# A change to a kernel

A Trainium2 kernel in Tile for eight cores. Each change is traced through the code before it is run; then its result is given, and at the end why.

## The inputs

From the reference program:

~~~python
D_MODEL = 1024
BATCH = 1
SEQ = 512
DEPTH = 1
DEC_BATCH = 1
DEC_SEQ = 1024
PAST_LEN = 128
N_FOURIER_GROUPS = 4
FOURIER_GROUP_DIM = 128
FOURIER_WIDTH = N_FOURIER_GROUPS * FOURIER_GROUP_DIM
N_RET_HEADS = 8
RET_QK_DIM = 64
RET_V_DIM = 128
RET_QK_WIDTH = N_RET_HEADS * RET_QK_DIM
RET_V_WIDTH = N_RET_HEADS * RET_V_DIM
CHUNK = 128
ROPE_THETA = 10000.0
D_FF = 2816
CONV_WIDTH = 3
NORM_EPS = 1e-6
GN_EPS = 1e-5
IN_SPLITS = [FOURIER_WIDTH, RET_QK_WIDTH, RET_QK_WIDTH, RET_V_WIDTH, RET_V_WIDTH, D_MODEL, D_MODEL]
IN_WIDTH = sum(IN_SPLITS)
kernel_name = "hybrid_fnet_retention_convglu_encoder"
_drawn_inputs = setup_float32
def setup_float32(seed: int = 0) -> dict:
    key = jax.random.key(0)
    ks = jax.random.split(key, 16)
    f32 = jnp.float32
    gamma0 = 1.0 - 2.0 ** (-5.0 - np.arange(N_RET_HEADS, dtype=np.float32))
    logit0 = jnp.asarray(np.log(gamma0 / (1.0 - gamma0)).astype(np.float32))
    decay_logit = logit0[None, None, :] + 0.05 * jax.random.normal(ks[7], (DEPTH, 2, N_RET_HEADS), f32)
    return {
        "x_prompt": jax.random.normal(ks[0], (BATCH, SEQ, D_MODEL), f32),
        "x_sample": jax.random.normal(ks[1], (DEC_BATCH, DEC_SEQ, D_MODEL), f32),
        "norm1_g": 1.0 + 0.02 * jax.random.normal(ks[2], (DEPTH, D_MODEL), f32),
        "w_in": jax.random.normal(ks[3], (DEPTH, D_MODEL, IN_WIDTH), f32) * D_MODEL ** -0.5,
        "w_four_proj": jax.random.normal(ks[4], (DEPTH, FOURIER_WIDTH, D_MODEL), f32) * FOURIER_WIDTH ** -0.5,
        "w_ret_proj": jax.random.normal(ks[5], (DEPTH, RET_V_WIDTH, D_MODEL), f32) * RET_V_WIDTH ** -0.5,
        "w_out": jax.random.normal(ks[6], (DEPTH, D_MODEL, D_MODEL), f32) * D_MODEL ** -0.5,
        "ret_decay_logit": decay_logit,
        "norm2_g": 1.0 + 0.02 * jax.random.normal(ks[8], (DEPTH, D_MODEL), f32),
        "w_up": jax.random.normal(ks[9], (DEPTH, D_MODEL, 2 * D_FF), f32) * D_MODEL ** -0.5,
        "conv_w": jax.random.normal(ks[10], (DEPTH, CONV_WIDTH, D_FF), f32) * CONV_WIDTH ** -0.5,
        "conv_b": 0.01 * jax.random.normal(ks[11], (DEPTH, D_FF), f32),
        "w_down": jax.random.normal(ks[12], (DEPTH, D_FF, D_MODEL), f32) * D_FF ** -0.5,
        "final_norm_g": 1.0 + 0.02 * jax.random.normal(ks[13], (D_MODEL,), f32),
    }
def setup_float32(seed=0):
    import zlib
    import numpy as np
    out = dict(_drawn_inputs(seed))
    spreads = {}
    factors = {'norm1_g': 3.409, 'norm2_g': 4.077, 'conv_b': 23.395, 'final_norm_g': 7.509}
    for name, (base, spread) in spreads.items():
        noise = np.random.default_rng([zlib.crc32(name.encode()), seed]).standard_normal(out[name].shape)
        drawn = base * np.exp(spread * noise) if base else spread * noise
        out[name] = __import__('jax').numpy.asarray(drawn.astype(out[name].dtype))
    for name, factor in factors.items():
        out[name] = (out[name] * factor).astype(out[name].dtype)
    return out
def setup_inputs():
    return {k: jnp.asarray(v).astype(jnp.bfloat16) for k, v in setup_float32(0).items()}
~~~

## The kernel

This version passes the check below. Parts that the changes do not touch are left out, as marked.

~~~python
import math
import ml_dtypes
import numpy as np
import concourse.bass as bass
import concourse.tile as tile
from concourse import mybir
from concourse.libnrt import (
    PhysicalAddress,
    get_dma_mask_from_physical,
    logical_to_physical_core_id,
)
BF = mybir.dt.bfloat16
F32 = mybir.dt.float32
I32 = mybir.dt.int32
AF = mybir.ActivationFunctionType
OP = mybir.AluOpType
AX = mybir.AxisListType
NCOL = 1542
# ... lines 19 to 22 left out
def _tables():
# ... lines 24 to 28 left out
    rope = np.concatenate([cq, cq, c, c, -sq, sq, -s, s], axis=1)
    t["rope"] = rope.reshape(8, 128, 256).transpose(1, 0, 2).astype(ml_dtypes.bfloat16)
    def seq(n):
        a = 2 * np.pi * ((np.arange(n)[:, None] * np.arange(n)[None, :]) % n) / n
        k = n // 128
        tab = np.stack([np.cos(a), -np.sin(a)], 0).reshape(2, k, 128, n)
        return tab.transpose(2, 0, 1, 3).astype(ml_dtypes.bfloat16)
    t["fs"] = seq(512)
    t["fp"] = seq(256)
    p1 = 2 * np.pi * np.arange(512) / 1024
    p2 = 2 * np.pi * np.arange(256) / 512
    tw = np.concatenate(
        [np.cos(p1).reshape(4, 128), np.cos(p2).reshape(2, 128), np.sin(p1).reshape(4, 128), np.sin(p2).reshape(2, 128)], 0
    )
    t["tw"] = tw.T.astype(np.float32)
    a = 2 * np.pi * ((np.arange(128)[:, None] * np.arange(128)[None, :]) % 128) / 128
    cc, ss = np.cos(a) / math.sqrt(128), np.sin(a) / math.sqrt(128)
    t["ch"] = np.concatenate(
        [cc[:, :64], ss[:, :64], cc[:, 64:], ss[:, 64:]], 1
    ).astype(ml_dtypes.bfloat16)
# ... lines 49 to 56 stand in the diff
    taken = 0
    out = {}
    order = sorted(range(8), key=lambda r: bin(get_dma_mask_from_physical(src_phys, dst_phys[r])).count("1"))
    for r in order:
        free = get_dma_mask_from_physical(src_phys, dst_phys[r]) & ~taken
        es = [e for e in range(16) if free >> e & 1][:2]
        assert len(es) == 2
        m = sum(1 << e for e in es)
# ... lines 65 to 67 left out
def kernel(tc: tile.TileContext, ins: dict, outs: list) -> None:
    nc = tc.nc
    tabs = {k: nc.inline_tensor(v, name="tab_" + k) for k, v in _tables().items()}
    x_p, x_s = ins["x_prompt"], ins["x_sample"]
    w_in = ins["w_in"]
    pid = nc.partition_id()
# ... lines 74 to 76 left out
    ):
        A1, A2, BB, CC = 0, 49408, 49408 + 90112, 49408 + 90112 + 49152
        cnt = [0]
        def at(off, shape, dt, name):
            return big.tile(shape, dt, name=name, offset=off)
        class Bump:
            def __init__(self, off, end):
                self.off, self.end = off, end
            def __call__(self, shape, dt, name):
                n = int(np.prod(shape[1:])) * mybir.dt.size(dt)
                n = (n + 31) // 32 * 32
                t = at(self.off, shape, dt, name)
                self.off += n
                assert self.off <= self.end, (name, self.off, self.end)
                return t
        def mm(shape=(128, 512)):
            cnt[0] += 1
            return ps.tile(list(shape), F32, name=f"mm{cnt[0]}", tag="mm", bufs=5)
        def tr():
            cnt[0] += 1
            return ps.tile([128, 8, 128], BF, name=f"tr{cnt[0]}", tag="tr", bufs=3)
        c = Bump(CC, CC + 24128)
        ident = c([128, 128], BF, "ident")
        ones = c([128, 128], BF, "ones")
        vecs = c([128, 128], F32, "vecs")
        xo = c([128, 8, 196], BF, "xo")
        uo = c([128, 8, 196], BF, "uo")
        sgr = c([128, 8, 196], BF, "sgr")
        ta = c([128, 8, 196], BF, "ta")
# ... lines 106 to 113 stand in the diff
        o_raw = a.off
        wf = a([128, 8, 128], BF, "wf")
        wqk = a([128, 8, 128], BF, "wqk")
        wv = a([128, 8, 128], BF, "wv")
        qq = at(o_raw, [128, 12, 128], BF, "qq")
        zk = at(o_raw + 3072, [128, 12, 128], BF, "zk")
# ... lines 120 to 148 stand in the diff
        rbuf = a([128, NCOL], BF, "rbuf")
        wg = [at(BB + 8192 * i, [128, 8, 512], BF, f"wg{i}") for i in range(6)]
        wfour = at(A1 + 24672, [128, 4, 1024], BF, "wfour")
        wret = at(A1 + 24672 + 8192, [128, 8, 1024], BF, "wret")
        wout = at(A1, [128, 8, 1024], BF, "wout")
        sc = nc.scalar
        sy = nc.sync
# ... lines 156 to 197 stand in the diff
            y0 = ti.bitcast(F32)
            src = y0
            for _ in range(2):
                ve.tensor_tensor(out=t, in0=src, in1=src, op=OP.mult)
# ... lines 202 to 262 stand in the diff
            for k in range(8):
                pe.transpose(p[:, k, :], xt[t][:, 128 * k : 128 * (k + 1)], ident[:])
            sc.activation(out=sqs[:], in_=xt[t][:], func=AF.Square, accum_out=ssq[:, t : t + 1])
            ve.tensor_copy(out=xT[:, :, coff[t] : coff[t] + 128], in_=p[:])
        def rst(lo, hi):
# ... lines 268 to 274 stand in the diff
                pe.matmul(
                    p[:, 0:384], lhsT=xT[:, k, coff[t] : coff[t] + 128], rhs=wall[:, k, :], start=k == 0, stop=k == 7
                )
            sc.activation(out=proj[:, t, :], in_=p[:, 0:384], func=AF.Copy, scale=rstd[:, t : t + 1])
        rcnt = [0]
        def ropes(t0, c0):
            a_, b_ = rtmp[2 * (rcnt[0] % 2)], rtmp[2 * (rcnt[0] % 2) + 1]
            rcnt[0] += 1
            src = proj[:, t0 : t0 + 4, 128:256]
            ve.tensor_tensor(out=a_[:], in0=src, in1=rope[:, c0 : c0 + 4, 0:128], op=OP.mult)
            s5 = proj[:, t0 : t0 + 4, 128:256].rearrange("p t (a h d) -> p t a h d", a=2, h=2)
            r5 = rope[:, c0 : c0 + 4, 128:256].rearrange("p t (a h d) -> p t a h d", a=2, h=2)
            b5 = b_[:].rearrange("p t (a h d) -> p t a h d", a=2, h=2)
# ... lines 288 to 299 stand in the diff
            p = tr()
            for i in range(4):
# ... lines 302 to 316 stand in the diff
            )
        def ret_states(t0, n):
            kvs = []
            for g in range(n // 4):
                p = mm()
                for i in range(4):
                    t = t0 + 4 * g + i
                    pe.matmul(p[:, 128 * i : 128 * (i + 1)], lhsT=kfb[:, t, :], rhs=proj[:, t, 256:384], start=True, stop=True)
                kvs.append(p)
            def kv(i, lo):
                return kvs[i // 4][lo : lo + 64, 128 * (i % 4) : 128 * (i % 4 + 1)]
            for i in range(n - 1):
                ve.scalar_tensor_tensor(
                    out=S[0:64, t0 + i + 1, :], in0=S[0:64, t0 + i, :], scalar=g128[0:64], in1=kv(i, 0), op0=OP.mult, op1=OP.add
                )
                b = n - 1 - i
                ve.scalar_tensor_tensor(
                    out=S[64:128, t0 + b - 1, :], in0=S[64:128, t0 + b, :], scalar=g128[64:128], in1=kv(b, 64),
                    op0=OP.mult, op1=OP.add,
                )
            sc.activation(out=Sb[:, t0 : t0 + n, :], in_=S[:, t0 : t0 + n, :], func=AF.Copy)
        ocnt = [0]
        def ret_out(t0):
            u = ocnt[0] % 2
            ocnt[0] += 1
            o = mm()
            for i in range(4):
                t = t0 + i
                sl = o[:, 128 * i : 128 * (i + 1)]
                pe.matmul(sl, lhsT=sT[:, t, :], rhs=proj[:, t, 256:384], start=True, stop=False)
# ... lines 347 to 363 stand in the diff
            f0 = proj[:, t0 : t0 + h, 0:128]
            f1 = proj[:, t0 + h : t0 + n, 0:128]
            lc, ls = lhsC[:, l0 : l0 + h, :], lhsS[:, l0 : l0 + h, :]
            ve.tensor_tensor(out=lc[:, :, 0:64], in0=f0[:, :, 0:64], in1=f1[:, :, 0:64], op=OP.add)
            ve.tensor_tensor(out=ls[:, :, 0:64], in0=f0[:, :, 64:128], in1=f1[:, :, 64:128], op=OP.add)
            o, m1, m2 = (ftm[:, i, 0:h, :] for i in range(3))
            gp.tensor_tensor(out=o, in0=f0, in1=f1, op=OP.subtract)
            ve.tensor_tensor(out=m1, in0=o, in1=tw[:, l0 : l0 + h].unsqueeze(2).to_broadcast([128, h, 128]), op=OP.mult)
            ve.tensor_tensor(out=m2, in0=o, in1=tw[:, 6 + l0 : 6 + l0 + h].unsqueeze(2).to_broadcast([128, h, 128]), op=OP.mult)
            ve.tensor_tensor(out=lc[:, :, 64:128], in0=m1[:, :, 0:64], in1=m2[:, :, 64:128], op=OP.subtract)
            ve.tensor_tensor(out=ls[:, :, 64:128], in0=m2[:, :, 0:64], in1=m1[:, :, 64:128], op=OP.add)
            p = mm()
            N = 64 * n
            for k in range(h):
                pe.matmul(p[:, 0:N], lhsT=lc[:, k, :], rhs=tab[:, 0, k, :], start=k == 0, stop=False)
                pe.matmul(p[:, 0:N], lhsT=ls[:, k, :], rhs=tab[:, 1, k, :], start=False, stop=k == h - 1)
            yv = ybuf[:, s0 : s0 + 2 * N].rearrange("p (m two) -> p m two", two=2)
# ... lines 381 to 412 stand in the diff
            for arm in tc.SwitchCoreId([mybir.EngineType.Pool], n=256):
                h = arm.logical % 8
                base = arm.logical - h
                phys = [logical_to_physical_core_id(base + r, node_id_4=arm.node_id_4, trn_type="TRN2") for r in range(8)]
                masks = _a2a_masks(arm.pa.phys, phys)
                trs = []
                for r in range(8):
                    pa = PhysicalAddress.from_phys(phys[r])
                    def dst(ap):
                        return bass.Dst(ap, rid=pa.rid, pnc=pa.pnc, write_sem=cc.sems[0].sem)
                    hp = 64 * (h % 2)
                    ps0, ss0 = PB - 1 + 64 * r, SB - 1 + 128 * r
                    trs.append(
                        bass.RemoteDMATransfer(
                            dma_engine_mask=masks[r],
                            pieces=[
                                ([ybuf[:, ps0 : ps0 + 66]], [dst(yrecv[hp : hp + 64, h // 2, 0:66])]),
                                ([ybuf[:, ss0 : ss0 + 130]], [dst(yrecv[hp : hp + 64, h // 2, 66:196])]),
                                ([rbuf[:, ps0 : ps0 + 66]], [dst(rrecv[:, h, 0:66])]),
                                ([rbuf[:, ss0 : ss0 + 130]], [dst(rrecv[:, h, 66:196])]),
                            ],
                            alu_op=bass.HOSTGEN_ALU_COPY,
                        )
# ... lines 436 to 459 stand in the diff
                mt = m + e
                for k in range(8):
                    pe.matmul(
                        p[:, 196 * e : 196 * (e + 1)], lhsT=wg[mt // 4][:, k, 128 * (mt % 4) : 128 * (mt % 4 + 1)],
                        rhs=uo[:, k, :], start=k == 0, stop=k == 7,
                    )
            dst_t = (sgr, ta, tb)[m // 8]
            j = m % 8
            p3 = p[:, 0:392].rearrange("p (e n) -> p e n", e=2)
            sc.activation(out=dst_t[:, j : j + 2, :], in_=p3, func=AF.Tanh, scale=0.5)
            if m < 8:
# ... lines 471 to 481 stand in the diff
                pe.matmul(p[:, 0:196], lhsT=wfour[:, k, 128 * m : 128 * (m + 1)], rhs=yrecv[:, k, :], start=k == 0, stop=k == 3)
            for k in range(8):
                pe.matmul(p[:, 196:392], lhsT=wret[:, k, 128 * m : 128 * (m + 1)], rhs=rrecv[:, k, :], start=k == 0, stop=k == 7)
            ve.scalar_tensor_tensor(out=ta[:, m, :], in0=ta[:, m, :], scalar=1.0, in1=p[:, 0:196], op0=OP.add, op1=OP.mult)
# ... lines 486 to 503 stand in the diff
            g = at(A2 + 8192 * i, [128, 8, 256], BF, f"wug{i}")
            v = at(A2 + 8192 * i + 4096, [128, 8, 256], BF, f"wuv{i}")
            sy.dma_start(out=g[:], in_=wu_k[:, :, 256 * i : 256 * (i + 1)])
            sy.dma_start(out=v[:], in_=wu_k[:, :, 2816 + 256 * i : 2816 + 256 * (i + 1)])
            wu.append((g, v))
        wd = []
        wd_k = ins["w_down"][0].rearrange("(k p) n -> p k n", p=128)
        for i in range(11):
            d = at(A1 + 4096 * i, [128, 2, 1024], BF, f"wd{i}")
# ... lines 513 to 532 stand in the diff
            for k in range(8):
# ... lines 534 to 599 stand in the diff
~~~

## The check

Each version is built for the chip and then run in the instruction-level simulator with its race detector on. The run must end, and the outputs must be finite and agree with the reference within bounds. A version can fail by a data race, a semaphore race, a deadlock, NaN or inf, wrong values, a read of memory that it has not written, or a refusal by the build. The simulator fills memory that was never written with NaN and refuses most reads of bytes that still belong to an earlier tile. Tile gives a tile its slot at its first write; tiles of one tag take their slots in the order in which the code first writes them, while other ready work may be reordered; a deadlock over slots is found when the kernel is built.

## Change 1, to the kernel above

~~~diff
--- before.py
+++ after.py
@@ -49,8 +49,9 @@
     j = np.arange(128)[:, None].astype(np.float64)
     i = np.arange(128)[None, :].astype(np.float64)
     eq = np.where(j < 64, i + 1, 128 - i)
-    pos = np.concatenate([eq, np.maximum(i - j, 0), np.maximum(j - i, 0), 127 - j, j], 1)
+    pos = np.concatenate([eq, np.maximum(i - j, 0), np.maximum(j - i, 0), 127 - j, j, t.pop("tw")], 1)
     t["pos"] = pos.astype(np.float32)
+    t["pair"] = (np.equal.outer(np.arange(128) % 64, np.arange(128) % 64) / 1024).astype(np.float32)
     t["id"] = np.eye(128).astype(ml_dtypes.bfloat16)
     return t
 def _a2a_masks(src_phys, dst_phys):
@@ -106,8 +107,10 @@
         tb = c([128, 8, 196], BF, "tb")
         yrecv = c([128, 4, 196], BF, "yrecv")
         rrecv = c([128, 8, 196], BF, "rrecv")
-        fing = c([128, 1024], BF, "fing")
-        small = c([128, 64], F32, "small")
+        fing = c([128, 512], BF, "fing")
+        small = c([128, 128], F32, "small")
+        pair = c([128, 128], F32, "pair")
+        lgb = c([128, 2], BF, "lgb")
         xT = at(A1, [128, 8, NCOL], BF, "xT")
         xt = [at(A1 + 24672 + 2048 * i, [128, 1024], BF, f"xt{i}") for i in range(12)]
         a = Bump(A2, A2 + 90112)
@@ -120,29 +123,32 @@
         o_t = a.off
         wfT = a([128, 8, 128], BF, "wfT")
         vrows = a([128, 128], BF, "vrows")
+        vrows1 = a([128, 128], BF, "vrows1")
         chn = a([128, 128], BF, "chn")
         kfb = a([128, 12, 128], BF, "kfb")
         wall = a([128, 8, 384], BF, "wall")
         fsT = a([128, 2, 4, 512], BF, "fsT")
         fpT = a([128, 2, 2, 256], BF, "fpT")
-        tw = a([128, 12], F32, "tw")
         lhsC = a([128, 6, 128], BF, "lhsC")
         lhsS = a([128, 6, 128], BF, "lhsS")
         ftm = a([128, 3, 4, 128], BF, "ftm")
         rope = a([128, 8, 256], BF, "rope")
         rtmp = [a([128, 4, 128], BF, f"rtmp{i}") for i in range(4)]
-        pos = a([128, 386], F32, "pos")
+        pos = a([128, 398], F32, "pos")
+        tw = pos[:, 386:398]
+        own_r = a([128, 3, 196], F32, "own_r")
+        own_i = a([128, 196], F32, "own_i")
+        dtm = a([128, 128], F32, "dtm")
         qdec = a([128, 128], BF, "qdec")
         dmat = a([128, 128], BF, "dmat")
         proj = a([128, 12, 384], BF, "proj")
-        qqT = a([128, 12, 128], BF, "qqT")
-        zkT = a([128, 12, 128], BF, "zkT")
+        qkT = a([128, 3, 8, 128], BF, "qkT")
         qfbT = a([128, 12, 128], BF, "qfbT")
         sT = a([128, 12, 128], BF, "sT")
         S = a([128, 12, 128], F32, "S")
         Sb = a([128, 12, 128], BF, "Sb")
         o_osq = a.off
-        osq = [a([128, 4, 128], F32, f"osq{i}") for i in range(2)]
+        osq = [a([128, 4, 128], BF, f"osq{i}") for i in range(2)]
         sqs = at(o_osq, [128, 1024], BF, "sqs")
         rtok = [a([128, 4, 128], BF, f"rtok{i}") for i in range(2)]
         ybuf = a([64, NCOL], BF, "ybuf")
@@ -156,42 +162,45 @@
         ve = nc.vector
         gp = nc.gpsimd
         pe = nc.tensor
-        sy.dma_start(out=ident[:], in_=tabs["id"][:, :])
-        for i in range(8):
-            sy.dma_start(out=xt[i][:], in_=x_s[0, 128 * i : 128 * (i + 1), :])
-        for i in range(4):
-            sy.dma_start(out=xt[8 + i][:], in_=x_p[0, 128 * i : 128 * (i + 1), :])
+        w_k = w_in[0].rearrange("(k p) n -> p k n", p=128)
+        ve.memset(vrows1[:], 0.0)
+        ve.memset(ones[:], 1.0)
         ve.memset(vrows[:], 0.0)
-        sc.dma_start(out=vrows[0:8, :], in_=ins["norm1_g"][0].rearrange("(k p) -> k p", p=128))
-        sc.dma_start(out=vrows[8:16, :], in_=ins["norm2_g"][0].rearrange("(k p) -> k p", p=128))
-        sc.dma_start(out=vrows[16:82, :], in_=ins["conv_w"][0].flatten().rearrange("(k p) -> k p", p=128))
-        sc.dma_start(out=vrows[82:104, :], in_=ins["conv_b"][0].rearrange("(k p) -> k p", p=128))
-        w_k = w_in[0].rearrange("(k p) n -> p k n", p=128)
+        sc.dma_start(out=vrows1[0:8, :], in_=ins["norm1_g"][0].rearrange("(k p) -> k p", p=128))
+        sc.dma_start(out=lgb[:], in_=ins["ret_decay_logit"][0].rearrange("a b -> b a").to_broadcast([128, 2]))
         sc.dma_start(out=wf[:], in_=w_k[:, :, bass.ds((pid // 2) * 128, 128)])
         sc.dma_start(out=wqk[:, :, 0:64], in_=w_k[:, :, bass.ds(pid * 64 + 512, 64)])
         sc.dma_start(out=wqk[:, :, 64:128], in_=w_k[:, :, bass.ds(pid * 64 + 1024, 64)])
         sc.dma_start(out=wv[:], in_=w_k[:, :, bass.ds(pid * 128 + 1536, 128)])
-        sc.dma_start(out=chn[:], in_=tabs["ch"][:, bass.ds((pid % 2) * 128, 128)])
-        lgx = small[:, 0:2]
-        lgb = at(CC + 24064, [128, 2], BF, "lgb")
-        sc.dma_start(out=lgb[:], in_=ins["ret_decay_logit"][0].rearrange("a b -> b a").to_broadcast([128, 2]))
-        sc.dma_start(out=pos[:], in_=tabs["pos"][:, :])
-        sc.dma_start(out=rope[:], in_=tabs["rope"][:, :, :])
-        sc.dma_start(out=tw[:], in_=tabs["tw"][:, :])
-        sc.dma_start(out=fsT[:], in_=tabs["fs"][:, :, :, :])
-        sc.dma_start(out=fpT[:], in_=tabs["fp"][:, :, :, :])
-        sc.dma_start(out=fing[:], in_=ins["final_norm_g"].rearrange("(o n) -> o n", o=1).to_broadcast([128, 1024]))
-        ve.memset(ones[:], 1.0)
-        gp.memset(zk[:], 0.0)
+        sy.dma_start(out=ident[:], in_=tabs["id"][:, :])
+        for i in range(3):
+            sy.dma_start(out=xt[i][:], in_=x_s[0, 128 * i : 128 * (i + 1), :])
+        sy.dma_start(out=chn[:], in_=tabs["ch"][:, bass.ds((pid % 2) * 128, 128)])
+        for i in range(3, 5):
+            sy.dma_start(out=xt[i][:], in_=x_s[0, 128 * i : 128 * (i + 1), :])
+        sy.dma_start(out=pos[:], in_=tabs["pos"][:, :])
+        for i in range(5, 8):
+            sy.dma_start(out=xt[i][:], in_=x_s[0, 128 * i : 128 * (i + 1), :])
+        sy.dma_start(out=rope[:], in_=tabs["rope"][:, :, :])
+        for i in range(4):
+            sy.dma_start(out=xt[8 + i][:], in_=x_p[0, 128 * i : 128 * (i + 1), :])
+        sy.dma_start(out=wg[0][:], in_=w_k[:, :, 2560:3072])
+        sy.dma_start(out=fsT[:], in_=tabs["fs"][:, :, :, :])
+        sy.dma_start(out=wg[1][:], in_=w_k[:, :, 3072:3584])
+        sy.dma_start(out=fpT[:], in_=tabs["fp"][:, :, :, :])
+        sy.dma_start(out=vrows[8:16, :], in_=ins["norm2_g"][0].rearrange("(k p) -> k p", p=128))
+        sy.dma_start(out=vrows[16:82, :], in_=ins["conv_w"][0].flatten().rearrange("(k p) -> k p", p=128))
+        sy.dma_start(out=vrows[82:104, :], in_=ins["conv_b"][0].rearrange("(k p) -> k p", p=128))
+        for i in range(2, 6):
+            sy.dma_start(out=wg[i][:], in_=w_k[:, :, 2560 + 512 * i : 2560 + 512 * (i + 1)])
+        sy.dma_start(out=wfour[:], in_=ins["w_four_proj"][0].rearrange("(k p) n -> p k n", p=128))
+        sy.dma_start(out=wret[:], in_=ins["w_ret_proj"][0].rearrange("(k p) n -> p k n", p=128))
+        sy.dma_start(out=wout[:], in_=ins["w_out"][0].rearrange("(k p) n -> p k n", p=128))
         gp.memset(S[:], 0.0)
         for lo, hi in ((0, 2), (514, 516), (1540, 1542)):
             gp.memset(xT[:, :, lo:hi], 0.0)
             gp.memset(ybuf[:, lo:hi], 0.0)
             gp.memset(rbuf[:, lo:hi], 0.0)
-        for i in range(6):
-            sy.dma_start(out=wg[i][:], in_=w_k[:, :, 2560 + 512 * i : 2560 + 512 * (i + 1)])
-        sy.dma_start(out=wfour[:], in_=ins["w_four_proj"][0].rearrange("(k p) n -> p k n", p=128))
-        sy.dma_start(out=wret[:], in_=ins["w_ret_proj"][0].rearrange("(k p) n -> p k n", p=128))
         ncount = [0]
         def newton(y, v, t, ti):
             ve.tensor_scalar(out=ti, in0=v.bitcast(I32), scalar1=-0.5, scalar2=float(0x5F3759DF), op0=OP.mult, op1=OP.add)
@@ -202,61 +211,71 @@
                 ve.scalar_tensor_tensor(out=t, in0=t, scalar=-0.5, in1=v, op0=OP.mult, op1=OP.mult)
                 ve.scalar_tensor_tensor(out=y, in0=t, scalar=1.5, in1=src, op0=OP.add, op1=OP.mult)
                 src = y
-        vp = tr()
-        pe.transpose(vp[:, 0, :], vrows[:], ident[:])
-        ve.tensor_copy(out=vecs[:], in_=vp[:, 0, :])
-        g1 = vecs[:, 0:8]
+        g1 = vecs[:, 104:112]
         g2 = vecs[:, 8:16]
+        lgx = small[:, 0:2]
+        lab = small[:, 2:4]
+        lg = small[:, 4:6]
+        lgq = small[:, 6:7]
+        kd = small[:, 7:9]
+        g128 = small[:, 9:10]
         ve.tensor_copy(out=lgx, in_=lgb[:])
-        lab = small[:, 2:4]
         ve.tensor_scalar(out=lab, in0=lgx, scalar1=-1.0, scalar2=None, op0=OP.mult)
         ve.tensor_tensor(out=lab, in0=lab, in1=lgx, op=OP.min)
         sc.activation(out=lab, in_=lab, func=AF.Exp)
         sc.activation(out=lab, in_=lab, func=AF.Ln, bias=1.0)
-        lg = small[:, 4:6]
         ve.scalar_tensor_tensor(out=lg, in0=lgx, scalar=0.0, in1=lab, op0=OP.min, op1=OP.subtract)
-        lgq = small[:, 6:7]
         ve.tensor_copy(out=lgq[0:64], in_=lg[0:64, 0:1])
         ve.tensor_copy(out=lgq[64:128], in_=lg[64:128, 1:2])
-        dtm = at(o_osq + 2048, [128, 128], F32, "dtm")
-        sc.activation(out=qdec[:], in_=pos[:, 0:128], func=AF.Exp, scale=lgq)
-        ve.tensor_scalar(out=dtm[:], in0=pos[:, 128:256], scalar1=lg[:, 0:1], scalar2=None, op0=OP.mult)
-        ve.scalar_tensor_tensor(out=dtm[:], in0=pos[:, 256:384], scalar=lg[:, 1:2], in1=dtm[:], op0=OP.mult, op1=OP.add)
-        sc.activation(out=dmat[:], in_=dtm[:], func=AF.Exp)
-        kd = small[:, 7:9]
-        sc.activation(out=kd[:, 0:1], in_=pos[:, 384:385], func=AF.Exp, scale=lg[:, 0:1])
-        sc.activation(out=kd[:, 1:2], in_=pos[:, 385:386], func=AF.Exp, scale=lg[:, 1:2])
-        g128 = small[:, 9:10]
         sc.activation(out=g128, in_=lgq, func=AF.Exp, scale=128.0)
-        wp = tr()
-        for k in range(8):
-            pe.transpose(wp[:, k, :], wf[:, k, :], ident[:])
-        ve.tensor_copy(out=wfT[:], in_=wp[:])
-        for half in range(2):
-            wm = mm()
-            for k in range(4):
-                pe.matmul(wm[:, 128 * k : 128 * (k + 1)], lhsT=wfT[:, 4 * half + k, :], rhs=chn[:], start=True, stop=True)
-            ve.tensor_tensor(
-                out=wall[:, 4 * half : 4 * half + 4, 0:128],
-                in0=wm[:].rearrange("p (k n) -> p k n", k=4),
-                in1=g1[:, 4 * half : 4 * half + 4].unsqueeze(2).to_broadcast([128, 4, 128]),
-                op=OP.mult,
+        def decay():
+            sc.activation(out=qdec[:], in_=pos[:, 0:128], func=AF.Exp, scale=lgq)
+            ve.tensor_scalar(out=dtm[:], in0=pos[:, 128:256], scalar1=lg[:, 0:1], scalar2=None, op0=OP.mult)
+            ve.scalar_tensor_tensor(
+                out=dtm[:], in0=pos[:, 256:384], scalar=lg[:, 1:2], in1=dtm[:], op0=OP.mult, op1=OP.add
             )
-        ve.tensor_tensor(
-            out=wall[:, :, 128:256], in0=wqk[:], in1=g1.unsqueeze(2).to_broadcast([128, 8, 128]), op=OP.mult
-        )
+            sc.activation(out=dmat[:], in_=dtm[:], func=AF.Exp)
+            sc.activation(out=kd[:, 0:1], in_=pos[:, 384:385], func=AF.Exp, scale=lg[:, 0:1])
+            sc.activation(out=kd[:, 1:2], in_=pos[:, 385:386], func=AF.Exp, scale=lg[:, 1:2])
         vmean = small[:, 16:24]
-        ve.tensor_reduce(out=vmean, in_=wv[:], axis=AX.X, op=OP.add)
-        ve.tensor_scalar(out=vmean, in0=vmean, scalar1=1.0 / 128, scalar2=None, op0=OP.mult)
-        for k in range(8):
-            ve.tensor_scalar(
-                out=wall[:, k, 256:384], in0=wv[:, k, :], scalar1=vmean[:, k : k + 1], scalar2=g1[:, k : k + 1],
-                op0=OP.subtract, op1=OP.mult,
-            )
+        def wall_prep():
+            vp = tr()
+            pe.transpose(vp[:, 0, :], vrows1[:], ident[:])
+            ve.tensor_copy(out=g1, in_=vp[:, 0, 0:8])
+            wp = tr()
+            for k in range(8):
+                pe.transpose(wp[:, k, :], wf[:, k, :], ident[:])
+            ve.tensor_copy(out=wfT[:], in_=wp[:])
+            for half in range(2):
+                wm = mm()
+                for k in range(4):
+                    pe.matmul(
+                        wm[:, 128 * k : 128 * (k + 1)], lhsT=wfT[:, 4 * half + k, :], rhs=chn[:], start=True, stop=True
+                    )
+                ve.tensor_tensor(
+                    out=wall[:, 4 * half : 4 * half + 4, 0:128],
+                    in0=wm[:].rearrange("p (k n) -> p k n", k=4),
+                    in1=g1[:, 4 * half : 4 * half + 4].unsqueeze(2).to_broadcast([128, 4, 128]),
+                    op=OP.mult,
+                )
+            for k in range(8):
+                ve.tensor_scalar(
+                    out=wall[:, k, 128:256], in0=wqk[:, k, :], scalar1=g1[:, k : k + 1], scalar2=None, op0=OP.mult
+                )
+            ve.tensor_reduce(out=vmean, in_=wv[:], axis=AX.X, op=OP.add)
+            ve.tensor_scalar(out=vmean, in0=vmean, scalar1=1.0 / 128, scalar2=None, op0=OP.mult)
+            for k in range(8):
+                ve.tensor_scalar(
+                    out=wall[:, k, 256:384], in0=wv[:, k, :], scalar1=vmean[:, k : k + 1], scalar2=g1[:, k : k + 1],
+                    op0=OP.subtract, op1=OP.mult,
+                )
+        def vecs_prep():
+            vp = tr()
+            pe.transpose(vp[:, 0, :], vrows[:], ident[:])
+            ve.tensor_copy(out=vecs[:, 0:104], in_=vp[:, 0, 0:104])
         ssq = small[:, 24:36]
         rstd = small[:, 36:48]
-        nt = small[:, 48:52]
-        nti = small[:, 52:56]
+        scr = iter(range(56, 128, 4))
         coff = [SB + 128 * i for i in range(8)] + [PB + 128 * i for i in range(4)]
         def xpose(t):
             p = tr()
@@ -268,7 +287,8 @@
             ve.tensor_scalar(
                 out=ssq[:, lo:hi], in0=ssq[:, lo:hi], scalar1=1.0 / 1024, scalar2=1e-6, op0=OP.mult, op1=OP.add
             )
-            newton(rstd[:, lo:hi], ssq[:, lo:hi], nt[:, 0 : hi - lo], nti[:, 0 : hi - lo].bitcast(I32))
+            q0, q1 = next(scr), next(scr)
+            newton(rstd[:, lo:hi], ssq[:, lo:hi], small[:, q0 : q0 + 4], small[:, q1 : q1 + 4].bitcast(I32))
         def project(t):
             p = mm()
             for k in range(8):
@@ -288,12 +308,12 @@
             for h in range(2):
                 ve.tensor_tensor(out=b5[:, :, :, h, :], in0=s5[:, :, :, 1 - h, :], in1=r5[:, :, :, h, :], op=OP.mult)
             ve.tensor_tensor(out=qq[:, t0 : t0 + 4, 0:64], in0=a_[:, :, 0:64], in1=b_[:, :, 0:64], op=OP.add)
-            ve.tensor_copy(out=qq[:, t0 : t0 + 4, 64:128], in_=qq[:, t0 : t0 + 4, 0:64])
+            ve.tensor_tensor(out=qq[:, t0 : t0 + 4, 64:128], in0=a_[:, :, 0:64], in1=b_[:, :, 0:64], op=OP.add)
             ve.tensor_tensor(out=zk[:, t0 : t0 + 4, 64:128], in0=a_[:, :, 64:128], in1=b_[:, :, 64:128], op=OP.add)
-            ve.tensor_scalar(
+            gp.tensor_scalar(
                 out=kfb[:, t0 : t0 + 4, 0:64], in0=zk[:, t0 : t0 + 4, 64:128], scalar1=kd[:, 0:1], scalar2=None, op0=OP.mult
             )
-            ve.tensor_scalar(
+            gp.tensor_scalar(
                 out=kfb[:, t0 : t0 + 4, 64:128], in0=zk[:, t0 : t0 + 4, 64:128], scalar1=kd[:, 1:2], scalar2=None, op0=OP.mult
             )
         def ret_scores(t0):
@@ -302,15 +322,15 @@
                 pe.transpose(p[:, i, :], qq[:, t0 + i, :], ident[:])
             for i in range(4):
                 pe.transpose(p[:, 4 + i, :], zk[:, t0 + i, :], ident[:])
-            sc.activation(out=qqT[:, t0 : t0 + 4, :], in_=p[:, 0:4, :], func=AF.Copy)
-            sc.activation(out=zkT[:, t0 : t0 + 4, :], in_=p[:, 4:8, :], func=AF.Copy)
+            g = t0 // 4
+            sc.activation(out=qkT[:, g, :, :], in_=p[:], func=AF.Copy)
             ve.tensor_tensor(
-                out=qfbT[:, t0 : t0 + 4, :], in0=qqT[:, t0 : t0 + 4, :],
+                out=qfbT[:, t0 : t0 + 4, :], in0=qkT[:, g, 0:4, :],
                 in1=qdec[:].unsqueeze(1).to_broadcast([128, 4, 128]), op=OP.mult,
             )
             s = mm()
             for i in range(4):
-                pe.matmul(s[:, 128 * i : 128 * (i + 1)], lhsT=zkT[:, t0 + i, :], rhs=qqT[:, t0 + i, :], start=True, stop=True)
+                pe.matmul(s[:, 128 * i : 128 * (i + 1)], lhsT=qkT[:, g, 4 + i, :], rhs=qkT[:, g, i, :], start=True, stop=True)
             ve.tensor_tensor(
                 out=sT[:, t0 : t0 + 4, :], in0=s[:].rearrange("p (t n) -> p t n", t=4),
                 in1=dmat[:].unsqueeze(1).to_broadcast([128, 4, 128]), op=OP.mult,
@@ -347,17 +367,17 @@
                 pe.matmul(sl, lhsT=qfbT[:, t, :], rhs=Sb[:, t, :], start=False, stop=True)
             o3 = o[:].rearrange("p (t n) -> p t n", t=4)
             sc.activation(out=osq[u][:], in_=o3, func=AF.Square)
-            v = small[:, 56:60]
+            qs = [next(scr) for _ in range(4)]
+            v, r, n0, n1 = (small[:, q : q + 4] for q in qs)
             ve.tensor_reduce(out=v, in_=osq[u][:], axis=AX.X, op=OP.add)
             ve.tensor_scalar(out=v, in0=v, scalar1=1.0 / 128, scalar2=1e-5, op0=OP.mult, op1=OP.add)
-            r = small[:, 60:64]
-            newton(r, v, nt[:], nti[:].bitcast(I32))
+            newton(r, v, n0, n1.bitcast(I32))
             ve.tensor_tensor(out=rtok[u][:], in0=o3, in1=r.unsqueeze(2).to_broadcast([128, 4, 128]), op=OP.mult)
             p = tr()
             for i in range(4):
                 pe.transpose(p[:, i, :], rtok[u][:, i, :], ident[:])
             sc.activation(
-                out=rbuf[:, coff[t0] : coff[t0] + 512], in_=p[:, 0:4, :].rearrange("p t n -> p (t n)"), func=AF.Copy
+                out=rbuf[:, coff[t0] : coff[t0] + 512], in_=p[:, 0:4, :].rearrange("p t n -> p (t n)"), func=AF.Copy, scale=0.5
             )
         def fourier(t0, n, tab, l0, s0):
             h = n // 2
@@ -381,32 +401,53 @@
             scale = 1.0 / math.sqrt(2 * N)
             sc.activation(out=yv[:, :, 0], in_=p[0:64, 0:N], func=AF.Copy, scale=scale)
             ve.tensor_scalar(out=yv[:, :, 1], in0=p[64:128, 0:N], scalar1=scale, scalar2=None, op0=OP.mult)
-        for t in range(4):
+        xosq = tb
+        def rsq_cols(v_ps):
+            v, t, y = own_r[:, 0, :], own_r[:, 1, :], own_r[:, 2, :]
+            ve.tensor_scalar(out=v, in0=v_ps, scalar1=1.0 / 1024, scalar2=1e-6, op0=OP.mult, op1=OP.add)
+            newton(y, v, t, own_i[:].bitcast(I32))
+            return y
+        def own_uo():
+            gp.tensor_tensor(out=xosq[:], in0=xo[:], in1=xo[:], op=OP.mult)
+            vo = mm()
+            for k in range(8):
+                pe.matmul(vo[:, 0:196], lhsT=ones[:], rhs=xosq[:, k, :], start=k == 0, stop=k == 7)
+            ro = rsq_cols(vo[:, 0:196])
+            gp.tensor_tensor(out=uo[:], in0=xo[:], in1=g1.unsqueeze(2).to_broadcast([128, 8, 196]), op=OP.mult)
+            gp.tensor_tensor(out=uo[:], in0=uo[:], in1=ro.unsqueeze(1).to_broadcast([128, 8, 196]), op=OP.mult)
+        for t in range(2):
+            xpose(t)
+        wall_prep()
+        for t in range(2, 4):
             xpose(t)
         rst(0, 4)
+        gp.memset(zk[:, :, 0:64], 0.0)
         for t in range(4, 8):
             xpose(t)
             project(t - 4)
         rst(4, 8)
+        decay()
         ropes(0, 0)
-        ret_scores(0)
         for t in range(8, 12):
             xpose(t)
             project(t - 4)
         rst(8, 12)
         ve.tensor_copy(out=xo[:, :, 0:66], in_=xT[:, :, bass.ds(pid * 64 + PB - 1, 66)])
         ve.tensor_copy(out=xo[:, :, 66:196], in_=xT[:, :, bass.ds(pid * 128 + SB - 1, 130)])
+        ret_scores(0)
         ropes(4, 4)
-        ret_states(0, 8)
-        ret_scores(4)
         for t in range(8, 12):
             project(t)
+        ret_scores(4)
+        ret_states(0, 8)
+        ropes(8, 0)
         fourier(0, 8, fsT, 0, SB)
+        ret_scores(8)
+        ret_states(8, 4)
+        vecs_prep()
+        own_uo()
         ret_out(0)
         ret_out(4)
-        ropes(8, 0)
-        ret_states(8, 4)
-        ret_scores(8)
         fourier(8, 4, fpT, 4, PB)
         ret_out(8)
         with tc.collective(replica_groups=[list(range(8))], shared_outs=[yrecv[:], rrecv[:]], sems=1) as cc:
@@ -436,24 +477,6 @@
                     )
                 cc.remote_dma_fused(trs)
             cc.wait_inc(cc.sems[0], 16, acquire=[yrecv[:], rrecv[:]])
-        xsq = at(BB, [128, 8, 196], BF, "xsq")
-        own_r = at(o_osq, [128, 3, 196], F32, "own_r")
-        def rsq_cols(v_ps):
-            v, t, y = own_r[:, 0, :], own_r[:, 1, :], own_r[:, 2, :]
-            ve.tensor_scalar(out=v, in0=v_ps, scalar1=1.0 / 1024, scalar2=1e-6, op0=OP.mult, op1=OP.add)
-            ti = own_i[:].bitcast(I32)
-            newton(y, v, t, ti)
-            return y
-        own_i = at(o_osq + 2368, [128, 196], F32, "own_i")
-        o_own2 = A2 + 90112
-        xosq = at(o_t, [128, 8, 196], BF, "xosq")
-        gp.tensor_tensor(out=xosq[:], in0=xo[:], in1=xo[:], op=OP.mult)
-        vo = mm()
-        for k in range(8):
-            pe.matmul(vo[:, 0:196], lhsT=ones[:], rhs=xosq[:, k, :], start=k == 0, stop=k == 7)
-        ro = rsq_cols(vo[:, 0:196])
-        for k in range(8):
-            ve.scalar_tensor_tensor(out=uo[:, k, :], in0=xo[:, k, :], scalar=g1[:, k : k + 1], in1=ro, op0=OP.mult, op1=OP.mult)
         for m in range(0, 24, 2):
             p = mm()
             for e in range(2):
@@ -471,11 +494,8 @@
                 ve.scalar_tensor_tensor(
                     out=sgr[:, j : j + 2, :], in0=sgr[:, j : j + 2, :], scalar=1.0, in1=p3, op0=OP.add, op1=OP.mult
                 )
-        sy.dma_start(out=wout[:], in_=ins["w_out"][0].rearrange("(k p) n -> p k n", p=128))
-        for k in range(8):
-            ve.scalar_tensor_tensor(
-                out=rrecv[:, k, :], in0=rrecv[:, k, :], scalar=0.5, in1=sgr[:, k, :], op0=OP.mult, op1=OP.mult
-            )
+        for k in range(0, 8, 4):
+            ve.tensor_tensor(out=rrecv[:, k : k + 4, :], in0=rrecv[:, k : k + 4, :], in1=sgr[:, k : k + 4, :], op=OP.mult)
         for m in range(8):
             p = mm()
             for k in range(4):
@@ -486,18 +506,13 @@
             ve.scalar_tensor_tensor(out=tb[:, m, :], in0=tb[:, m, :], scalar=1.0, in1=p[:, 196:392], op0=OP.add, op1=OP.mult)
             gp.tensor_tensor(out=ta[:, m, :], in0=ta[:, m, :], in1=tb[:, m, :], op=OP.add)
         x2 = xo
-        vn = mm()
         for m in range(8):
             p = mm()
             for k in range(8):
                 pe.matmul(p[:, 0:196], lhsT=wout[:, k, 128 * m : 128 * (m + 1)], rhs=ta[:, k, :], start=k == 0, stop=k == 7)
             ve.scalar_tensor_tensor(out=x2[:, m, :], in0=p[:, 0:196], scalar=0.5, in1=xo[:, m, :], op0=OP.mult, op1=OP.add)
-            gp.tensor_tensor(out=tb[:, m, :], in0=x2[:, m, :], in1=x2[:, m, :], op=OP.mult)
-        for m in range(8):
-            pe.matmul(vn[:, 0:196], lhsT=ones[:], rhs=tb[:, m, :], start=m == 0, stop=m == 7)
-        r2 = rsq_cols(vn[:, 0:196])
-        for k in range(8):
-            ve.scalar_tensor_tensor(out=uo[:, k, :], in0=x2[:, k, :], scalar=g2[:, k : k + 1], in1=r2, op0=OP.mult, op1=OP.mult)
+            sc.activation(out=uo[:, m, :], in_=x2[:, m, :], func=AF.Copy, scale=g2[:, m : m + 1])
+            sc.activation(out=tb[:, m, :], in_=x2[:, m, :], func=AF.Square)
         wu = []
         wu_k = ins["w_up"][0].rearrange("(k p) n -> p k n", p=128)
         for i in range(11):
@@ -513,20 +528,24 @@
             wd.append(d)
         for i in (6, 7, 8, 9, 10, 0, 1, 2, 3, 4, 5):
             sy.dma_start(out=wd[i][:], in_=wd_k[:, 2 * i : 2 * i + 2, :])
-        b = Bump(BB + 3200, BB + 49152)
+        fg = ins["final_norm_g"].rearrange("(h n) -> h n", h=2)
+        for h in range(2):
+            sy.dma_start(out=fing[64 * h : 64 * h + 64, :], in_=fg[h : h + 1, :].to_broadcast([64, 512]))
+        sy.dma_start(out=pair[:], in_=tabs["pair"][:, :])
+        b = Bump(BB, BB + 49152)
         hT = b([128, 22, 194], BF, "hT")
-        recvS = b([128, 8, 1024], BF, "recvS")
-        recvP = b([128, 4, 1024], BF, "recvP")
-        outS = b([128, 1024], BF, "outS")
-        outP = b([64, 1024], BF, "outP")
+        recv = [b([128, 8, 512], BF, f"recv{i}") for i in range(3)]
+        outb = [b([128, 512], BF, f"outb{i}") for i in range(3)]
         fsq = b([128, 512], BF, "fsq")
         hgs = [b([128, 196], BF, f"hg{i}") for i in range(3)]
         hcs = [b([128, 194], BF, f"hc{i}") for i in range(3)]
         ges = [b([128, 194], BF, f"ge{i}") for i in range(3)]
-        fsm = b([128, 16], F32, "fsm")
-        gp.memset(recvS[:], 0.0)
-        gp.memset(recvP[:], 0.0)
-        for i in range(22):
+        fsm = b([128, 32], F32, "fsm")
+        r2s = b([128, 3, 196], F32, "r2s")
+        r2i = b([128, 196], F32, "r2i")
+        r2b = b([128, 196], BF, "r2b")
+        r2 = r2s[:, 2, :]
+        def up_mm(i):
             g, v = wu[i // 2]
             cs = slice(128 * (i % 2), 128 * (i % 2) + 128)
             p = mm()
@@ -534,66 +553,79 @@
                 pe.matmul(p[:, 0:196], lhsT=g[:, k, cs], rhs=uo[:, k, :], start=k == 0, stop=k == 7)
             for k in range(8):
                 pe.matmul(p[:, 196:392], lhsT=v[:, k, cs], rhs=uo[:, k, :], start=k == 0, stop=k == 7)
+            return p
+        def up_post(i, p):
             hg, hc, ge = hgs[i % 3], hcs[i % 3], ges[i % 3]
             def cw(j):
                 return vecs[:, 16 + 22 * j + i : 17 + 22 * j + i]
-            sc.activation(out=hg[:], in_=p[:, 0:196], func=AF.Copy)
-            ve.tensor_scalar(out=hc[:], in0=hg[:, 0:194], scalar1=cw(0), scalar2=None, op0=OP.mult)
-            ve.scalar_tensor_tensor(out=hc[:], in0=hg[:, 1:195], scalar=cw(1), in1=hc[:], op0=OP.mult, op1=OP.add)
+            ve.tensor_tensor(out=hg[:], in0=p[:, 0:196], in1=r2, op=OP.mult)
+            sc.activation(out=hc[:], in_=hg[:, 1:195], func=AF.Identity, scale=cw(1), bias=vecs[:, 82 + i : 83 + i])
+            ve.scalar_tensor_tensor(out=hc[:], in0=hg[:, 0:194], scalar=cw(0), in1=hc[:], op0=OP.mult, op1=OP.add)
             ve.scalar_tensor_tensor(out=hc[:], in0=hg[:, 2:196], scalar=cw(2), in1=hc[:], op0=OP.mult, op1=OP.add)
-            sc.activation(out=ge[:], in_=hc[:], func=AF.Gelu, bias=vecs[:, 82 + i : 83 + i])
+            sc.activation(out=ge[:], in_=hc[:], func=AF.Gelu)
+            gp.tensor_tensor(out=ge[:], in0=ge[:], in1=r2b[:, 1:195], op=OP.mult)
             ve.tensor_tensor(out=hT[:, i, :], in0=ge[:], in1=p[:, 197:391], op=OP.mult)
-        def down(rows, hsl, xsl, dst, fs0):
-            pp = []
-            for hf in range(2):
-                p = mm()
-                for i in range(22):
+        p0 = up_mm(0)
+        vn = mm()
+        for m in range(8):
+            pe.matmul(vn[:, 0:196], lhsT=ones[:], rhs=tb[:, m, :], start=m == 0, stop=m == 7)
+        ve.tensor_scalar(out=r2s[:, 0, :], in0=vn[:, 0:196], scalar1=1.0 / 1024, scalar2=1e-6, op0=OP.mult, op1=OP.add)
+        newton(r2, r2s[:, 0, :], r2s[:, 1, :], r2i[:].bitcast(I32))
+        ve.tensor_copy(out=r2b[:], in_=r2)
+        up_post(0, p0)
+        for i in range(1, 22):
+            up_post(i, up_mm(i))
+        def down(bi, h0):
+            p = mm()
+            ob = outb[bi]
+            for m in range(4):
+                for hf in range(2):
                     pe.matmul(
-                        p[0:rows, :], lhsT=hT[:, i, hsl], rhs=wd[i // 2][:, i % 2, 512 * hf : 512 * (hf + 1)],
-                        start=i == 0, stop=False,
+                        p[64 * hf : 64 * hf + 64, 128 * m : 128 * (m + 1)], lhsT=x2[:, 4 * hf + m, h0 + 1 : h0 + 65],
+                        rhs=ident[:], start=m == 0, stop=False,
                     )
-                for m in range(4):
+            for i in range(22):
+                for hf in range(2):
                     pe.matmul(
-                        p[0:rows, 128 * m : 128 * (m + 1)], lhsT=x2[:, 4 * hf + m, xsl], rhs=ident[:], start=False, stop=m == 3
+                        p[64 * hf : 64 * hf + 64, :], lhsT=hT[:, i, h0 : h0 + 64],
+                        rhs=wd[i // 2][:, i % 2, 512 * hf : 512 * (hf + 1)], start=False, stop=i == 21,
                     )
-                sc.activation(out=fsq[0:rows, :], in_=p[0:rows, :], func=AF.Square, accum_out=fsm[0:rows, fs0 + hf : fs0 + hf + 1])
-                pp.append(p)
-            v = fsm[0:rows, fs0 + 2 : fs0 + 3]
-            ve.tensor_tensor(out=v, in0=fsm[0:rows, fs0 : fs0 + 1], in1=fsm[0:rows, fs0 + 1 : fs0 + 2], op=OP.add)
-            ve.tensor_scalar(out=v, in0=v, scalar1=1.0 / 1024, scalar2=1e-6, op0=OP.mult, op1=OP.add)
-            y = fsm[0:rows, fs0 + 3 : fs0 + 4]
-            newton(y, v, fsm[0:rows, fs0 + 4 : fs0 + 5], fsm[0:rows, fs0 + 5 : fs0 + 6].bitcast(I32))
-            for hf in range(2):
-                cs = slice(512 * hf, 512 * (hf + 1))
-                ve.scalar_tensor_tensor(
-                    out=dst[0:rows, cs], in0=pp[hf][0:rows, :], scalar=y, in1=fing[0:rows, cs], op0=OP.mult, op1=OP.mult
-                )
-        down(64, slice(0, 64), slice(1, 65), outP, 0)
-        down(128, slice(66, 194), slice(67, 195), outS, 8)
-        with tc.collective(
-            replica_groups=[list(range(8))], shared_outs=[recvS[:], recvP[:]], sems=1, alternate_barrier_sems=True
-        ) as cc:
-            for arm in tc.SwitchCoreId([mybir.EngineType.Pool], n=256):
-                r = arm.logical % 8
-                base = arm.logical - r
-                phys = [logical_to_physical_core_id(base + q, node_id_4=arm.node_id_4, trn_type="TRN2") for q in range(8)]
-                pa = PhysicalAddress.from_phys(phys[0])
-                def dst(ap):
-                    return bass.Dst(ap, rid=pa.rid, pnc=pa.pnc, write_sem=cc.sems[0].sem)
-                cc.remote_dma_fused(
-                    [
-                        bass.RemoteDMATransfer(
-                            dma_engine_mask=get_dma_mask_from_physical(arm.pa.phys, phys[0]),
-                            pieces=[
-                                ([outP[:]], [dst(recvP[64 * (r % 2) : 64 * (r % 2) + 64, r // 2, :])]),
-                                ([outS[:]], [dst(recvS[:, r, :])]),
-                            ],
-                            alu_op=bass.HOSTGEN_ALU_COPY,
-                        )
+            f = [fsm[:, 8 * bi + q : 8 * bi + q + 1] for q in range(6)]
+            sc.activation(out=fsq[:], in_=p[:], func=AF.Square, accum_out=f[0])
+            q = mm()
+            pe.matmul(q[:, 0:1], lhsT=pair[:], rhs=f[0], start=True, stop=True)
+            ve.tensor_scalar(out=f[1], in0=q[:, 0:1], scalar1=1e-6, scalar2=None, op0=OP.add)
+            newton(f[2], f[1], f[3], f[4].bitcast(I32))
+            ve.scalar_tensor_tensor(out=ob[:], in0=p[:], scalar=f[2], in1=fing[:], op0=OP.mult, op1=OP.mult)
+            rv = recv[bi]
+            with tc.collective(
+                replica_groups=[list(range(8))], shared_outs=[rv[:]], sems=1, alternate_barrier_sems=True
+            ) as cc:
+                for arm in tc.SwitchCoreId([mybir.EngineType.Pool], n=256):
+                    r = arm.logical % 8
+                    base = arm.logical - r
+                    phys = [
+                        logical_to_physical_core_id(base + q, node_id_4=arm.node_id_4, trn_type="TRN2") for q in range(8)
                     ]
-                )
-                if r == 0:
-                    tot = sum(bin(get_dma_mask_from_physical(q, phys[0])).count("1") for q in phys)
-                    cc.wait_inc(cc.sems[0], tot, acquire=[recvS[:], recvP[:]])
-        sy.dma_start(out=outs[0][0].rearrange("(j p) n -> p j n", p=128), in_=recvP[:])
-        sc.dma_start(out=outs[1][0].rearrange("(j p) n -> p j n", p=128), in_=recvS[:])
+                    pa = PhysicalAddress.from_phys(phys[0])
+                    d = bass.Dst(rv[:, r, :], rid=pa.rid, pnc=pa.pnc, write_sem=cc.sems[0].sem)
+                    cc.remote_dma_fused(
+                        [
+                            bass.RemoteDMATransfer(
+                                dma_engine_mask=get_dma_mask_from_physical(arm.pa.phys, phys[0]),
+                                srcs=[ob[:]], dsts=[d], alu_op=bass.HOSTGEN_ALU_COPY,
+                            )
+                        ]
+                    )
+                    if r == 0:
+                        tot = sum(bin(get_dma_mask_from_physical(q, phys[0])).count("1") for q in phys)
+                        cc.wait_inc(cc.sems[0], tot, acquire=[rv[:]])
+            if bi == 0:
+                ov = outs[0][0].rearrange("(r t) (h c) -> h t r c", t=64, h=2)
+            else:
+                ov = outs[1][0].rearrange("(r e t) (h c) -> e h t r c", t=64, e=2, h=2)[bi - 1]
+            for h, eng in ((0, sy), (1, sc)):
+                eng.dma_start(out=ov[h], in_=rv[64 * h : 64 * h + 64, :, :])
+        down(0, 0)
+        down(1, 66)
+        down(2, 130)
~~~

### Trace

1. The hunks in order.
   - Tables: `tw` joins `pos`, and an f32 `pair` table of 1/1024 entries is added.
   - Constants: `fing` is halved, `small` doubled, `pair` and `lgb` are Bump tiles.
   - Area A2: `vrows1` and `qkT` are new, `own_r`, `own_i` and `dtm` are now Bump tiles, `osq` becomes bf16.
   - Loads: reordered over `sy` and `sc`. `wout` moves into the prologue, before the `xT` memsets.
   - Preparation is wrapped in functions. `g1` moves to `vecs[:, 104:112]`, and scratch comes from `scr`.
   - `ropes`, `ret_scores`, `ret_out`: kfb moves to GpSimd, and 0.5 is folded into `rbuf`.
   - `own_uo` moves before the exchange, with `xosq = tb`.
   - Second norm: `r2` is applied after the up matmul.
   - Tail: three `down` blocks on both partition halves, three collectives, `recv` without memset, split output DMAs.

2. Constants in bytes: ident 256, ones 256, vecs 512, five tiles of 3136 (15680), yrecv 1568, rrecv 3136 give 21408. Then fing 1024, small 512, pair 512 and lgb 32 give 23488. The limit is 24128, so it fits.

3. Area A2 in bytes: wf, wqk, wv 6144; wfT 8192; vrows, vrows1, chn 8960; kfb 12032; wall 18176; fsT 26368; fpT 28416; lhsC, lhsS 31488; ftm 34560; rope 38656; rtmp 42752; pos (1592, padded to 1600) 44352; own_r 46720; own_i 47520; dtm 48032; qdec, dmat 48544; proj 57760; qkT 63904; qfbT 66976; sT 70048; S 76192; Sb 79264; osq 81312; rtok 83360; ybuf 86464; rbuf 89568. The limit is 90112, so 544 bytes remain. `sqs` is 2048 bytes and covers exactly the two bf16 `osq` tiles. Their first writes come in `ret_out`, after every `xpose` in code order.

4. Area BB: hT 8544, recv 24576, outb 3072, fsq 1024, nine small tiles of 416 (3744), fsm 128, r2s 2368, r2i 800, r2b 416. The total is 44672, under 49152.

5. `scr = iter(range(56, 128, 4))` yields 18 values. Three `rst` calls take 6 and three `ret_out` calls take 12, in total 18. The last value is 124, and 124:128 ends at the width of `small`. `next` never runs dry, and no two uses share columns.

6. `tw = pos[:, 386:398]`: eq, two position matrices and two columns fill 386, and the popped table adds 12. Its f32 form is kept. The `tabs["pos"]` DMA writes all 398 columns before `fourier`.

7. `g1`: `wall_prep` writes columns 104:112. `vecs_prep` later writes 0:104 only, so `g1` survives. `vrows1` is zeroed before its eight rows are loaded, so the transpose reads no unwritten row. `kd` is written by `decay()` before `ropes(0, 0)` in code order. GpSimd's kfb operands are all in SBUF.

8. `zk` lies on the end of `wqk` and on `wv`. Its memset now follows `wall_prep`, which holds the last reads of both. The upper columns are written by `ropes` before `pe.transpose`.

9. Does the early `wout` load take A1 ahead of `xT`? `wout` covers A1 to A1+16384, and `xT` covers the first 24672 bytes. `xT` is first written by `gp.memset(xT[:, :, lo:hi], 0.0)`, which the code places after the `wout` load. If `wout` owned the bytes first, its release would need the out projection, hence the exchange, hence `xT`: a cycle. In front of it on `sy` stands `wfour` at A1+24672, which lies on `xt[0]` to `xt[3]`. Those tiles are released only after `xpose(0..3)`, whose copies write `xT`. With `sy` taking its loads in code order, `wout` comes behind a load that already needs `xT` owned, while the GpSimd memset of `xT` waits for nothing but `gp.memset(S[:], 0.0)`. The order holds through that queue. It would break only if the scheduler let `wout` pass the blocked `wfour`, which the printed lines do not settle. This stays a risk.

10. PSUM tags: mm 5 plus tr 3 banks make 8. In `ret_states(0, 8)` two mm tiles live together. At the up stage `p0` and `vn` live together; `vn` is read by the `tensor_scalar`, then `up_post(0, p0)` frees `p0`. In `down` both `p` and `q` live. None of these needs a sixth slot.

11. `own_uo` writes `xosq`, which is `tb`; the tanh later overwrites it after the `vo` matmuls, a tracked WAR on one tile. `rsq_cols` initialises v, t and y before each is read.

12. Algebra: `rbuf` carries 0.5, so `rrecv * sgr` equals the old product. `uo = x2 * g2` lacks r2; `hg` multiplies by `r2`, and `ge * r2b[:, 1:195]` meets `p[:, 197:391]`, the same columns. The convolution bias enters once, through Identity. Halo columns beyond a sequence end hold zeros times a finite r2.

13. `down`: for m = 0, `start` is true for hf 0 on partitions 0–63 and for hf 1 on 64–127. By the Trainium skill's PSUM page, `first_mm` clears the bank only on the quadrants written, so neither half clears the other. For m = 1 to 3 the bits of the new columns are clear and the write overwrites. For i = 0 to 21 the bits are set over all 512 columns, so it adds. The pairs share a row tile and differ in column tile.

14. `q = pair.T @ f[0]` is f32 on both sides. Output partition p sums p and p±64 over 1024, the mean square of the whole row. `down(1, 66)` reads x2 columns 67:131, tokens 0–63, and `down(2, 130)` reads 131:195. The views `e h t r c` index [64, 8, 512] on both sides.

15. `recv` has lost its memset. On core 0 eight senders fill `rv[:, r, :]`, r = 0 to 7, and `wait_inc(..., tot, acquire=[rv[:]])` precedes the output DMA. On cores 1 to 7 nothing lands, yet `eng.dma_start(out=ov[h], in_=rv[...])` still runs. The physical bytes are old `wg` weights, loaded and finite, because BB+8544 to BB+33120 lies within the six `wg` tiles. The collective names `rv` in `shared_outs`, as the first one does for `yrecv`, which also had no local write. Only core 0 ever held a full result, so the other outputs cannot be the compared ones. Whether the simulator objects to that read on other cores is the second risk.

16. The three late collectives use distinct `recv` and `outb` tiles, and core 0 waits for `tot` before it enters the next, so increments of successive blocks do not mix at the wait.

17. Weighing: spaces, counts, algebra and accumulation close. The riskiest accesses are the early `wout` load over `xT`, held by `wfour` ahead of it on `sy`, and the unfilled `recv` read off core 0, covered by `shared_outs=[rv[:]]`. Neither is a certain failure, so the forecast is a pass, with a slot deadlock as the first alternative and an unwritten read as the second.

Verdict before the run: it passes the check (chance of passing: 66 in 100).

### Result

The version deadlocked.

~~~text
concourse.bass_interp.DeadlockException: Deadlock detected!
Tile tr8_317 (needed by I-318, InstMatmult from kernel.py::283) is waiting for a slot of tag 'tr' of pool 'ps' (bufs=3); all of that tag's slots are held by tr1_241, tr2_252, tr7_306.
Tile recv0_1591 (needed by I-2224, InstRemoteDMABroadcastHostgenTriggerAnt from kernel.py::601) is waiting for a slot of tag 'offset=148064 bytes=8192 bufs=1 align_bytes=32' of pool 'big' (bufs=1); live tiles on the bytes of that tag's free slots: wg1_175, wg2_176.
Tile wfour_180 (needed by I-219, InstDMACopy from kernel.py::196) is waiting for a slot of tag 'offset=24672 bytes=8192 bufs=1 align_bytes=32' of pool 'big' (bufs=1); live tiles on the bytes of that tag's free slots: xt3_125.
Tile wret_181 (needed by I-220, InstDMACopy from kernel.py::197) is waiting for a slot of tag 'offset=32864 bytes=16384 bufs=1 align_bytes=32' of pool 'big' (bufs=1); live tiles on the bytes of that tag's free slots: xt10_132, xt11_133, xt4_126, xt5_127, xt6_128, xt7_129, xt8_130, xt9_131.
Tile xT_121 (needed by I-223, InstMemset from kernel.py::201) is waiting for a slot of tag 'offset=0 bytes=24672 bufs=1 align_bytes=32' of pool 'big' (bufs=1); live tiles on the bytes of that tag's free slots: wout_182.
Tile wuv0_1522 (needed by I-1524, InstDMACopy from kernel.py::522) is waiting for a slot of tag 'offset=53504 bytes=4096 bufs=1 align_bytes=32' of pool 'big' (bufs=1); live tiles on the bytes of that tag's free slots: zk_138.
Tile wuv1_1526 (needed by I-1528, InstDMACopy from kernel.py::522) is waiting for a slot of tag 'offset=61696 bytes=4096 bufs=1 align_bytes=32' of pool 'big' (bufs=1); live tiles on the bytes of that tag's free slots: wall_144.
Tile wug2_1529 (needed by I-1531, InstDMACopy from kernel.py::521) is waiting for a slot of tag 'offset=65792 bytes=4096 bufs=1 align_bytes=32' of pool 'big' (bufs=1); live tiles on the bytes of that tag's free slots: fsT_145, wall_144.
[cut]
~~~

## Trying a fix

Step 9 names this cycle: `xT_121` (I-223) waits on `wout_182`. Slots follow program order of first writes, so `wfour_180`, stuck on `xt3_125`, protects nothing; `tr8_317` lacks a slot behind the `xT` copies. The early `wout` load must follow the `xT` memsets. The message is cut.

~~~diff
--- before.py
+++ after.py
@@ -196,5 +196,4 @@
         sy.dma_start(out=wfour[:], in_=ins["w_four_proj"][0].rearrange("(k p) n -> p k n", p=128))
         sy.dma_start(out=wret[:], in_=ins["w_ret_proj"][0].rearrange("(k p) n -> p k n", p=128))
-        sy.dma_start(out=wout[:], in_=ins["w_out"][0].rearrange("(k p) n -> p k n", p=128))
         gp.memset(S[:], 0.0)
         for lo, hi in ((0, 2), (514, 516), (1540, 1542)):
@@ -202,4 +201,5 @@
             gp.memset(ybuf[:, lo:hi], 0.0)
             gp.memset(rbuf[:, lo:hi], 0.0)
+        sy.dma_start(out=wout[:], in_=ins["w_out"][0].rearrange("(k p) n -> p k n", p=128))
         ncount = [0]
         def newton(y, v, t, ti):
~~~

With the memsets first, `xT` owns A1, and `wout` waits only for the last `project` and the two `xo` copies, none of which needs a load behind it on `sy`. No space total changes. The deadlock could have hidden the read of the unfilled `recv` tiles on cores 1 to 7, or a semaphore race between the three tail collectives. These hold the forecast at a moderate pass. Chance of passing: 64 in 100.

The patched version read memory that it had not written, or went out of bounds.

~~~text
concourse.bass_interp.WorkerFailure: Worker process crashed during simulation: 5 (exit code 1), 6 (exit code 1), 7 (exit code 1), 8 (exit code 1)
Worker 5 raised RuntimeError: Attempt to read data for sbuf tensor recv0_1591 (id: 116) accessed memory that's potentially conflicting with
- wg1_175 (line 82, id: 74)
- wg2_176 (line 82, id: 75)
~~~

### A second try, on top of the first

The first fault is gone: the build no longer deadlocks over `wout`, and a second fault that it hid now shows. Worker 5 reads `recv0_1591` while `wg1_175` and `wg2_176` still own the bytes. All senders of `down` address `phys[0]`, so only core 0's `rv` is filled; elsewhere nothing writes it, yet every core runs `eng.dma_start(out=ov[h], in_=rv[...])`. `recv0` starts at BB+8544 and ends at BB+16736, within `wg[1]` and `wg[2]`. Naming `rv` in `shared_outs` writes no byte. The change set this off by deleting the memsets of `recvS` and `recvP`. Each of the three `recv` tiles needs a local write on every core ahead of its collective; `recv1` and `recv2` have the same slip. Zeroing them where the old memsets stood supplies that and leaves the output lines common to all cores.

~~~diff
--- before.py
+++ after.py
@@ -546,4 +546,6 @@
         r2b = b([128, 196], BF, "r2b")
         r2 = r2s[:, 2, :]
+        for i in range(3):
+            gp.memset(recv[i][:], 0.0)
         def up_mm(i):
             g, v = wu[i // 2]
~~~

The memsets write every byte of the three tiles on all cores, before the collectives that name them, as in the version that passed. They wait only for the gate matmuls' use of `wg`, so they close no cycle, and no space total changes. On core 0 the remote writes must stay ordered after the zeroing, which the collective did for `recvS`. What remains is a semaphore race between the three collectives, or values. Chance of passing: 77 in 100.

The patched version passed the check.

The run confirms that the two mends together satisfy the check; that the moved `wout` load ended the deadlock was already shown by the first try. The patched version was not run on a chip. The patch cures both faults. The second try asks for a local write on every core, which is more than the rule needs: the eight sends fill core 0's `recv` tiles, so only cores 1 to 7 need the zeroing. It gives up the removal of the `recv` memset, and `wout` now waits for `xT`'s release. Keeping the output DMAs to core 0 would be another place to mend; no run tested it.

## Why change 1 failed

Of tiles placed by offset that overlap, Tile keeps the first writes in program order, each waiting for the last use of the earlier ones on its bytes. Before the change the `wout` load stood after the gate loop, behind the uses of `xT`.

The second rule is the check's: most reads of bytes that still belong to an earlier tile are refused. The memsets of `recvS` and `recvP` had met it on the cores that receive nothing.

On a chip. The build stops while the instructions are being ordered, so no program exists and nothing reaches a chip.

The trace in hindsight. Step 9 went wrong. It built the exact cycle, then closed it with "The order holds through that queue". Between `wout` and `xT`, which overlap, the printed order of first writes alone decides, and it puts `wout` first; a blocked `wfour` ahead on `sy` cannot turn that round. The step called the matter unsettled and still let the forecast rest on it.

Step 10 counted `mm` tiles living together but did not ask what frees a `tr` slot: a copy into `xT`.

Step 15 found the unfilled read off core 0, and the first try's run refused it. That the old `wg` bytes are finite closes nothing, since ownership decides. Its comparison with `yrecv` fails too: the first exchange sends to all eight cores, while the late ones send to core 0 alone. Step 17 repeated both slips, in "held by `wfour` ahead of it on `sy`" and in "covered by `shared_outs=[rv[:]]`", and so its "Neither is a certain failure" is false.

`cc.wait_inc` only declares that the semaphore will gain the count, and as written here it holds no engine. Core 0's later accesses to the `rv` named in `acquire=` wait for the count. The patched version passed with the three collectives unchanged.

To carry over. When a load is hoisted above the first write of a tile that shares its bytes, check which tile is written first in code and whether the hoisted tile's release depends on the other. A blocked load ahead of it on the same queue is no protection. When a memset is dropped from a receive buffer, check that on every core that reads the buffer, a send or another write fills the bytes that it reads.
